# A change to a kernel

A Trainium2 kernel in raw Bass. Each change is traced through the code before it is run; then its result is given, and at the end why.

## The inputs

From the reference program:

~~~python
D_MODEL = 1024
BATCH = 1
SEQ = 1024
DEPTH = 2
DEC_BATCH = 1
DEC_SEQ = 32
PAST_LEN = 1024
CHUNK = 64
QBLOCK = 128
D_MIX = D_MODEL
M_HEADS = 8
M_DK = 64
M_DV = 64
M_WIDTH = M_HEADS * M_DV
A_HEADS = 8
NOPE_DIM = 64
ROPE_DIM = 32
V_DIM = 64
A_WIDTH = A_HEADS * V_DIM
Q_RANK = 256
KV_RANK = 256
ROPE_THETA = 10000.0
D_FF = -(-8 * D_MODEL // (3 * 256)) * 256
RMS_EPS = 1e-6
F_BIAS_INIT = 3.0
ATTN_SCALE = (NOPE_DIM + ROPE_DIM) ** -0.5
IN_SIZES = (M_HEADS * M_DK, M_HEADS * M_DK, M_WIDTH, M_WIDTH, 2 * M_HEADS, Q_RANK, KV_RANK, ROPE_DIM)
D_IN = 2 * M_HEADS * M_DK + 2 * M_WIDTH + 2 * M_HEADS + Q_RANK + KV_RANK + ROPE_DIM
kernel_name = "hymba_mlstm_mla_streaming_step"
_drawn_inputs = setup_inputs
def setup_inputs(seed: int = 0) -> dict:
    key = jax.random.key(seed)
    ks = jax.random.split(key, 24)
    f32 = jnp.float32
    def nrm(k, shape, scale):
        return jax.random.normal(k, shape, f32) * scale
    def gain(k, shape):
        return 1.0 + 0.05 * jax.random.normal(k, shape, f32)
    b_gates = jnp.concatenate([nrm(ks[8], (DEPTH, M_HEADS), 0.1),
                               F_BIAS_INIT + nrm(ks[9], (DEPTH, M_HEADS), 0.5)], axis=-1)
    return {
        "x_prompt": nrm(ks[0], (BATCH, SEQ, D_MODEL), 1.0),
        "x_sample": nrm(ks[1], (DEC_BATCH, DEC_SEQ, D_MODEL), 1.0),
        "cache_ckv": nrm(ks[2], (DEPTH, DEC_BATCH, PAST_LEN, KV_RANK), 1.0),
        "cache_krope": nrm(ks[3], (DEPTH, DEC_BATCH, PAST_LEN, ROPE_DIM), 1.0),
        "state_mlstm_C": nrm(ks[4], (DEPTH, DEC_BATCH, M_HEADS, M_DK, M_DV), 0.5),
        "state_mlstm_n": nrm(ks[5], (DEPTH, DEC_BATCH, M_HEADS, M_DK), 0.5),
        "state_mlstm_m": nrm(ks[6], (DEPTH, DEC_BATCH, M_HEADS), 1.0),
        "g_pre_mix": gain(ks[10], (DEPTH, D_MODEL)),
        "g_post_mix": gain(ks[11], (DEPTH, D_MODEL)),
        "g_pre_ffn": gain(ks[12], (DEPTH, D_MODEL)),
        "g_post_ffn": gain(ks[13], (DEPTH, D_MODEL)),
        "w_in": nrm(ks[7], (DEPTH, D_MODEL, D_IN), D_MODEL ** -0.5),
        "b_gates": b_gates,
        "g_mlstm_head": gain(ks[14], (DEPTH, M_WIDTH)),
        "g_q_norm": gain(ks[15], (DEPTH, Q_RANK)),
        "w_uq": nrm(ks[16], (DEPTH, Q_RANK, A_HEADS * (NOPE_DIM + ROPE_DIM)), Q_RANK ** -0.5),
        "g_kv_norm": gain(ks[17], (DEPTH, KV_RANK)),
        "w_ukv": nrm(ks[18], (DEPTH, KV_RANK, A_HEADS * (NOPE_DIM + V_DIM)), KV_RANK ** -0.5),
        "w_out": nrm(ks[19], (DEPTH, D_MIX, D_MODEL), D_MIX ** -0.5),
        "w_ffn_in": nrm(ks[20], (DEPTH, D_MODEL, 2 * D_FF), D_MODEL ** -0.5),
        "w_ffn_out": nrm(ks[21], (DEPTH, D_FF, D_MODEL), D_FF ** -0.5),
    }
def setup_inputs(seed=0):
    import zlib
    import numpy as np
    out = dict(_drawn_inputs(seed))
    spreads = {}
    factors = {'g_q_norm': 4.183}
    for name, (base, spread) in spreads.items():
        noise = np.random.default_rng([zlib.crc32(name.encode()), seed]).standard_normal(out[name].shape)
        drawn = base * np.exp(spread * noise) if base else spread * noise
        out[name] = jnp.asarray(drawn.astype(out[name].dtype))
    for name, factor in factors.items():
        out[name] = (out[name] * factor).astype(out[name].dtype)
    return out
~~~

## The kernel

This version passes the check below. Parts that the changes do not touch are left out, as marked.

~~~python
from contextlib import ExitStack
import concourse.bass as bass
from concourse import mybir
F32 = mybir.dt.float32
F32R = mybir.dt.float32r
ALU = mybir.AluOpType
ACT = mybir.ActivationFunctionType
AX = mybir.AxisListType.X
P = 128
D = 1024
KT = D // P
SEQ, DEC, PAST = 1024, 32, 1024
T = SEQ + DEC
NG = 3
TG = T // NG
LAYERS = 2
HEADS, HD = 8, 64
PAIRS = HEADS // 2
ROPE = 32
RANK = 256
# ... lines 21 to 26 left out
KEYS = T + PAST
HB = HD + 1
SLAB = 1024
BANK = 512
# ... lines 31 to 41 left out
SET_PAIRS, SET_OUT, SET_FFN = 1, (21, 0), (25, 4)
SET_USES = (91, 70)
TILES = 161
TILE_PAIRS, TILE_LATENT, TILE_OUT, TILE_FFN = 1, 17, 21, 29
NORMS = 6
# ... lines 47 to 51 left out
BLOCKS = [(_kt, _kt * P, 512) for _kt in range(4)] + [(_kt, max(512, _kt * P), SEQ) for _kt in range(8)]
# ... lines 53 to 55 left out
def encoder_step(nc, a, o):
    with ExitStack() as ctx:
        base = -(-nc.sbuf_base // 32) * 32
        room = (nc.sbuf_usable_end - base) // 32 * 32
        ctx.enter_context(nc.sbuf_tensor("arena", [P, room // 4], F32))
        place = [0]
        def home(name, col, cols, dt=F32, rows=P):
            return nc.alloc_sbuf_tensor_at(name, [rows, cols], dt, offset=base + 4 * col)
# ... lines 64 to 68 left out
        def sem(name):
            return ctx.enter_context(nc.semaphore(name))
        X = sb("residual", KT * T)
        Y = sb("branch", KT * T)
        STAGE = place[0]
# ... lines 74 to 77 left out
        W2 = sb("work", 2 * T)
        SS = sb("sum_squares", T)
        RS = sb("rstd", T)
        N4COL = place[0]
        N4 = sb("gates_by_token", CH * 32)
        UCOL = place[0]
        UROW = sb("b_minus_m", TP, rows=8)
        TRIG = home("trig", UCOL, T)[64:128, :]
        IDN = sb("identity", P)
        ONES = sb("ones", P)
# ... lines 88 to 96 left out
        SMALL = sb("small", 64)
# ... lines 98 to 100 left out
        PS = ctx.enter_context(nc.psum_tensor("acc", [P, 8 * BANK], F32))
        x_spill = nc.dram_tensor("x_spill", [P, KT * T], F32, kind="Internal").ap()
        def bank(b, w, rows=(0, P), off=0):
            return PS[rows[0]:rows[1], b * BANK + off:b * BANK + off + w]
        def pset(s, rows=(0, P)):
            return PS[rows[0]:rows[1], 3 * s * BANK:3 * (s + 1) * BANK].rearrange("p (n c) -> p n c", n=3)[:, :, 0:TG]
        def by(ap, n):
            return ap.rearrange("p (n c) -> p n c", n=n)
# ... lines 109 to 112 left out
        def xt(k):
            return X[:, k * T:(k + 1) * T]
        def yt(k):
            return Y[:, k * T:(k + 1) * T]
        QT, KTT, VT, OM = X[:, 0:TP], X[:, TP:2 * TP], X[:, 2 * TP:3 * TP], X[:, 3 * TP:3 * TP + T]
        KW = X[:, 4 * TP:5 * TP]
        VX = X[:, 5 * TP:5 * TP + CH * 2 * HB]
        C0 = 5 * TP + CH * 2 * HB
        CS = X[:, C0:C0 + 11 * 2 * HB]
        def cs(c, rows=(0, P), cols=(0, 2 * HB)):
            return X[rows[0]:rows[1], C0 + c * 2 * HB + cols[0]:C0 + c * 2 * HB + cols[1]]
        def gt(i, c0=0, c1=TP):
            return Y[0:8, i * TP + c0:i * TP + c1]
        G4 = 5 * TP
        QTS = (QT, Y[:, 4 * T:4 * T + TP])
        KTS = (KTT, Y[:, 4 * T + TP:4 * T + 2 * TP])
# ... lines 129 to 136 stand in the diff
        CQH, CQL = home("cq_hi", STAGE, 2 * T, F32R), home("cq_lo", STAGE + 2 * T, 2 * T, F32R)
        CKH, CKL = home("ckv_hi", STAGE + 4 * T, 2 * T, F32R), home("ckv_lo", STAGE + 6 * T, 2 * T, F32R)
        HEAD0, HEAD1 = STAGE + 8 * T, STAGE + 8 * T + 4 * SEQ
        QH = [home(f"q_hi{i}", c, SEQ, F32R) for i, c in enumerate((HEAD0, HEAD1))]
        QL = [home(f"q_lo{i}", c + SEQ, SEQ, F32R) for i, c in enumerate((HEAD0, HEAD1))]
        KH = [home(f"k_hi{i}", c + 2 * SEQ, SEQ, F32R) for i, c in enumerate((HEAD0, HEAD1))]
# ... lines 143 to 152 stand in the diff
        PTT = Y[:, 4 * T:4 * T + 2048]
        QS, PT9 = home("sample_q", N4COL, 256), home("sample_p_new", N4COL, 256)
        KRF = Y[64:96, 6 * T:6 * T + KEYS]
        KRRAW = 7 * T
        VN = X[:, 0:8 * 768]
        QF = X[0:96, 6144:6144 + SEQ]
        KF = X[0:64, 7168:7168 + SEQ], W2[0:64, T:T + SEQ]
        WUKT = W2[0:64, 0:2048]
        PR = [SS[:, 0:BANK], SS[:, BANK:2 * BANK], RS[:, 0:BANK], RS[:, BANK:2 * BANK]]
# ... lines 162 to 164 left out
        raw_free = [sem("raw_free0"), sem("raw_free1")]
        slab_ready = [sem(f"slab_ready{i}") for i in range(3)]
        slab_free = [sem(f"slab_free{i}") for i in range(3)]
        tile_done = sem("tile_done")
        emptied = [sem("set_emptied0"), sem("set_emptied1")]
# ... lines 170 to 176 stand in the diff
        gate_exps, gate_turned, gates_ready = sem("gate_exps"), sem("gate_turned"), sem("gates_ready")
        m_stored = sem("m_stored")
        mixer_cleared = sem("mixer_cleared")
        state_loaded, state_stored, states_ready = sem("state_loaded"), sem("state_stored"), sem("states_ready")
        chain_done, vx_tail, kv_turned, vx_ready, kw_ready, upd_ready = sem("chain_done"), sem("vx_tail"), sem("kv_turned"), sem("vx_ready"), sem("kw_ready"), sem("upd_ready")
        u_split, u_ready, pt_ready = sem("u_split"), sem("u_ready"), sem("pt_ready")
# ... lines 183 to 185 left out
        cache_loaded, rows_known = sem("cache_loaded"), sem("rows_known")
        lat_scaled, lat_hi, lat_ready = sem("lat_scaled"), sem("lat_hi"), sem("lat_ready")
        cache_turned, cache_taken, new_taken = sem("cache_turned"), sem("cache_taken"), sem("new_taken")
        kr_mul, kr_turned, kr_full = sem("kr_mul"), sem("kr_turned"), sem("kr_full")
# ... lines 190 to 213 left out
        def _(sp):
# ... lines 215 to 225 left out
            for l in range(LAYERS):
                one = bass.ds(l, 1)
                sp.wait_ge(raw_free[0], l * RAW_USES[0] + 1)
                g = RAW[:, 0:SLAB].rearrange("p (k c) -> p k c", k=KT)
                for dst, src, n in ((0, COL_G, 8), (32, COL_G + 8, 8), (64, COL_KR, 32), (96, COL_KR + 16, 16), (112, COL_KR, 16)):
                    sp.dma_start(g[:, :, dst:dst + n], w_in[one, :, :, src:src + n].rearrange("l p k c -> (l p) k c")).then_inc(gate_raw_landed, 16)
# ... lines 232 to 246 left out
                for p in range(PAIRS - 1):
                    for i in range(3):
                        pair_slab(p + 1, i)
                    sp.wait_ge(chain_done, l * PAIRS + p + 1)
# ... lines 251 to 254 left out
                sp.wait_ge(chain_done, (l + 1) * PAIRS)
                latent_slab(3)
                store_states(PAIRS - 1)
                for k in range(2):
                    sp.wait_ge(raw_free[k], l * RAW_USES[k] + RAW_UQ[k] + 1)
                    hs = RAW[:, k * SLAB:(k + 1) * SLAB].rearrange("p (h c) -> p h c", h=HEADS)
                    for dst, src, n in ((0, 0, 96), (96, 80, 16), (112, 64, 16)):
                        sp.dma_start(hs[:, :, dst:dst + n], w_uq[one, :, k, :, src:src + n].rearrange("l p h c -> (l p) h c")).then_inc(uq_landed[k], 16)
# ... lines 263 to 287 left out
        def _(pool):
# ... lines 289 to 291 left out
            def split(l, slot, use, landed, count, to=None, to_use=None):
# ... lines 293 to 297 left out
                pool.tensor_tensor(hi, raw, ONES[:, 0:1].broadcast_to([P, SLAB]), ALU.mult)
# ... lines 299 to 305 left out
                    pool.wait_ge(hi_ready, (l * 2 + i) * KT + k + 1)
                    pool.tensor_tensor(HL[:, k * T:(k + 1) * T], yt(k), HH[:, k * T:(k + 1) * T], ALU.subtract).then_inc(h_ready_pool, 1)
            with pool.Fori(0, LAYERS) as l:
                split(l, 0, 0, gate_raw_landed, (l + 1) * 16 * 5)
                before_norm(l, 0)
# ... lines 311 to 324 stand in the diff
                    for e in range(2):
                        raw = RAW[:, k * SLAB:(k + 1) * SLAB].rearrange("p (h s c) -> p s h c", s=2, h=HEADS)[:, e]
                        hi, lo = wide(WKH[:, k * SLAB:(k + 1) * SLAB])[:, e], wide(WKL[:, k * SLAB:(k + 1) * SLAB])[:, e]
                        pool.tensor_tensor(hi, raw, ONES[:, 0:1].unsqueeze(2).broadcast_to([P, HEADS, HD]), ALU.mult)
                        pool.drain()
# ... lines 330 to 332 left out
                places = IDN[96:112, 96:104].unsqueeze(2).broadcast_to([16, 8, 64])
                column = lambda c: RC[96:112, c:c + 1].unsqueeze(2).broadcast_to([16, 8, 64])
                def constant_rows(i):
                    pool.tensor_tensor(chunk(KH[i], 0), column(0), column(0), ALU.mult)
                    pool.tensor_tensor(chunk(KH[i], 1), places, column(0), ALU.add)
# ... lines 338 to 340 left out
                    pool.tensor_tensor(chunk(QH[i], 0), places, column(1), ALU.mult)
                    pool.tensor_tensor(chunk(QH[i], 1), column(2), column(2), ALU.mult)
# ... lines 343 to 346 left out
                    pool.tensor_tensor(KL[i][64:96], KRF[:, 0:SEQ], KH[i][64:96], ALU.subtract)
# ... lines 348 to 360 left out
                pool.wait_ge(lat_ready, l * 4 + 4)
                pool.wait_ge(new_taken, l + 1)
                one32 = ONES[:, 0:1].unsqueeze(2).broadcast_to([P, 32, HD])
                pool.tensor_tensor(VN.rearrange("p (j c) -> p j c", c=192)[:, :, 64:128], one32, one32, ALU.mult).then_inc(v_ones, 1)
# ... lines 365 to 386 left out
        def _(pe):
# ... lines 388 to 393 left out
            def wait_set(l, s, use):
                pe.wait_ge(emptied[s], l * SET_USES[s] + use + 1)
# ... lines 396 to 423 left out
            def mean_square(l, i, summed, count, total=SS):
                pe.wait_ge(summed, count)
                for n in range(NG):
                    mm = pe.matmul(bank(n, TG), ONES[:, :], total[:, n * TG:(n + 1) * TG], start=True, stop=True)
                mm.then_inc(ms_ready, 1)
            def sum_squares(l, i):
                for k in range(KT):
# ... lines 431 to 434 left out
                    mm.then_inc(sq_added if k < KT - 1 else ms_ready, 1)
# ... lines 436 to 446 left out
            with pe.Fori(0, LAYERS) as l:
                sum_squares(l, 0)
                mm = product(l, 0, 0, 0, 0, ready=h_tile(l, 0))
                mm.then_inc(tile_done, 1)
                pe.drain().then_inc(slab_free[0], 1)
                def fill(p, a, b):
                    for t in range(a, b):
# ... lines 454 to 456 left out
                        if k == KT - 1:
                            mm.then_inc(tile_done, 1)
                def mlstm(p, par):
# ... lines 460 to 467 left out
                    pe.transpose(bank(7, P, off=P), KTS[par][:, last], IDN[:, :]).then_inc(kv_turned, 1)
# ... lines 469 to 487 left out
                    pe.wait_ge(u_split, l + 1)
                    pe.wait_ge(states_ready, u + 1)
                    u_rows(0)
                    for g in range(3):
# ... lines 492 to 519 left out
                        for c in range(CG):
                            mm = pe.transpose(bank(6, P, off=c * P), HBUF[:, c * P:(c + 1) * P], IDN[:, :])
# ... lines 522 to 526 left out
                for c in range(CH):
                    mm = pe.transpose(PS[:, 3 * BANK + c * P:3 * BANK + (c + 1) * P], X[:, G4 + c * P:G4 + (c + 1) * P], IDN[:, :])
                for j in range(PAIRS):
                    mm = pe.matmul(bank(6, CH, off=j * CH), SEL[:, j * P:(j + 1) * P], SMALL[0:8, 40:40 + CH], start=True, stop=True)
                mm.then_inc(gate_turned, 1)
                fill(0, 2 * KT, 4 * KT)
                pe.drain().then_inc(slab_free[1], 1)
                pe.wait_ge(gates_ready, l + 1)
                mlstm(0, 0)
                mlstm(1, 1)
# ... lines 537 to 552 stand in the diff
                    h, k = j // 2, j % 2
                    out, src = PS[0:64, 3 * BANK + j * P:3 * BANK + (j + 1) * P], RAW[:, k * SLAB + h * P:k * SLAB + h * P + 64]
                    if j == 0:
                        pe.matmul(out, src, IDN[:, :], start=True, stop=True)
# ... lines 557 to 566 stand in the diff
                            w, x = slice(k * SLAB + h * P, k * SLAB + (h + 1) * P), slice(k * T + n * BANK, k * T + (n + 1) * BANK)
                            mm = three(bank(n, BANK), SH[:, w], SL[:, w], CQH[:, x], CQL[:, x], k == 0, k == 1)
                    mm.then_inc(q_proj, 1)
                    if h == HEADS - 1:
                        pe.drain().then_inc(slab_free[0], 1)
                        pe.drain().then_inc(slab_free[1], 1)
                def k_pair(p):
                    for n in range(2):
                        for k in range(2):
                            w, x = slice(k * SLAB + p * P, k * SLAB + (p + 1) * P), slice(k * T + n * BANK, k * T + (n + 1) * BANK)
                            mm = three(bank(n, BANK), WKH[:, w], WKL[:, w], CKH[:, x], CKL[:, x], k == 0, k == 1)
# ... lines 578 to 580 left out
                    for j in range(j0, j1):
                        i, k0, k1 = MAX_BLOCKS[j]
                        if j >= len(banks):
                            pe.wait_ge(smax_taken, hd * NM + j - len(banks) + 1)
                        pe.matmul(bank(banks[j % len(banks)], k1 - k0), QH[i2][0:MROWS, i * P:(i + 1) * P], KH[i2][0:MROWS, k0:k1], start=True, stop=True)                          .then_inc(smax_ready, 1)
# ... lines 586 to 592 stand in the diff
                q_head(0)
                for h in range(HEADS):
                    for k in range(2):
                        w, x = slice(k * SLAB + h * P, k * SLAB + (h + 1) * P), slice(k * T + SEQ, k * T + T)
                        mm = three(bank(2, DEC, off=h * DEC), SH[:, w], SL[:, w], CQH[:, x], CQL[:, x], k == 0, k == 1)
# ... lines 598 to 600 left out
                for c in range(CH):
                    w = P if c < CH - 1 else DEC
# ... lines 603 to 605 left out
                    for j in range(2):
                        pe.transpose(bank(b, P, (0, w), j * P), X[:, (2 + j) * T + c * P:(2 + j) * T + c * P + w], IDN[:, :])
                    pe.transpose(bank(b, ROPE, (0, w), 2 * P), KRF[:, c * P:c * P + w], IDN[64:96, 64:96]).then_inc(nat_turned, 1)
                pe.wait_ge(sq_nope, l + 1)
                for h in range(HEADS):
                    for k in range(2):
                        mm = pe.matmul(bank(7, DEC, off=k * 256 + h * DEC), WUKT[:, (2 * h + k) * P:(2 * h + k + 1) * P],
                                       QS[0:64, h * DEC:(h + 1) * DEC], start=True, stop=True)
                mm.then_inc(absorbed, 1)
                pe.wait_ge(lat_ready, l * 4 + 4)
                pe.wait_ge(wkv_ready, (l + 1) * 2)
                for kt in range(8):
                    b = 3 + kt % 4
                    if kt >= 4:
                        pe.wait_ge((v_even, v_odd)[kt % 2], l * 4 + (kt - 4) // 2 + 1)
                    else:
                        pe.wait_ge(nat_staged, l * CH + (9 if kt == 0 else kt + 5))
# ... lines 623 to 650 left out
                for e in range(2):
# ... lines 652 to 656 left out
                    pe.transpose(PS[0:DEC, at + SEQ:at + SEQ + P], src[:, 0:DEC], IDN[:, :]).then_inc(ss_turned, 1)
# ... lines 658 to 677 left out
                def scores(h, b):
                    hd, i2 = l * HEADS + h, h % 2
                    kt, q0, q1 = BLOCKS[b]
# ... lines 681 to 688 left out
                def mixed(h, b):
                    hd = l * HEADS + h
                    kt, q0, q1 = BLOCKS[b]
# ... lines 692 to 700 left out
                    pe.matmul(PS[:, 6 * BANK + q0:6 * BANK + q1], VN[:, v:v + P], PR[b % 4][:, 0:q1 - q0], start=kt == 0,
                              stop=kt == (3 if b < NHALF else 7)).then_inc(pv_done, 1)
# ... lines 703 to 727 left out
                with pe.Fori(0, KT // 2) as m:
                    product(l, 0, SLAB_OUT[0] + m, 0, SET_OUT[0] + m, ready=lambda k: pe.wait_ge(mix_ready, l * KT + k + 1)).then_inc(tile_done, 1)
                    product(l, 1, SLAB_OUT[1] + m, 1, SET_OUT[1] + m, frees=(0,)).then_inc(tile_done, 1)
# ... lines 731 to 733 left out
                def inner(step, s, set_use, frees, ready=None):
                    slot, use = step
                    product(l, slot, use, s, set_use, frees, ready).then_inc(tile_done, 1)
                def outer(g, slots, s0, set_uses, frees):
# ... lines 738 to 740 left out
                    for m in range(KT):
# ... lines 742 to 753 left out
                        mm.then_inc(tile_done, 1)
# ... lines 755 to 781 left out
        def _(act):
            def square(l, i, k, src):
                act.activation(W2[:, (k % 2) * T:(k % 2 + 1) * T], src, ACT.Square).then_inc(sq_ready, 1)
# ... lines 785 to 790 left out
            def rstd(l, i, width, out=RS):
                act.wait_ge(ms_ready, l * NORMS + i + 1)
                act.activation(by(out[:, 0:T], 3), pset(0), ACT.Ln, bias=CONST[:, 0:1], scale=1.0 / width)
                act.drain()
                act.activation(out[:, 0:T], out[:, 0:T], ACT.Exp, scale=-0.5).then_inc(rs_ready, 1)
            def hi_of_h(l, i):
                for k in range(KT):
                    act.wait_ge(scaled, l * 2 * KT + i * KT + k + 1)
                    act.activation(HH[:, k * T:(k + 1) * T], yt(k), ACT.Copy).then_inc(hi_ready, 1)
            act.dma_start(IDN[:, :], a["identity"]).then_inc(const_loaded, 16)
# ... lines 801 to 807 left out
            act.dma_start(W2[0:DEC, 0:D], a["x_sample"][0, :, :]).then_inc(x_loaded[4], 16)
            with nc.allow_non_contiguous_dma("gains, once"):
# ... lines 810 to 813 left out
                act.dma_start(by(GM[:, :], LAYERS), a["g_mlstm_head"].rearrange("l (k p) -> p l k", p=P),
# ... lines 815 to 826 left out
                act.dma_start(ONES[:, :], a["ones"]).then_inc(const_loaded, 16)
                act.dma_start(SMALL[:, :], a["zeros"]).then_inc(const_loaded, 16)
                act.dma_start(TRIG, a["trig"]).then_inc(const_loaded, 16)
            act.wait_ge(const_loaded, CONSTS)
            with act.Fori(0, LAYERS) as l:
                one = bass.ds(l, 1)
                act.preload_act_table_set("natural_log_exp_and_others")
                squares_of_x(l, 0, x_ready)
# ... lines 835 to 847 stand in the diff
                        act.activation(by(dst[:, 0:T], 3), pset(0), func, scale=scale).then_inc(emptied[0], 1)
                act.wait_ge(f_ready, l + 1)
                act.activation(gt(3, 0, T), gt(2, 0, T), ACT.Exp)
                act.drain()
# ... lines 852 to 855 left out
                act.activation(SMALL[0:8, 40:40 + CH], SMALL[0:8, 30:30 + CH], ACT.Exp)
                act.activation(X[0:8, G4:G4 + TP], gt(1), ACT.Exp).then_inc(gate_exps, 1)
                act.activation(X[32:40, G4:G4 + TP], gt(4), ACT.Exp).then_inc(gate_exps, 1)
                act.activation(X[64:72, G4:G4 + TP], gt(2), ACT.Exp, scale=-1.0).then_inc(gate_exps, 1)
                act.activation(X[96:104, G4:G4 + TP], gt(0), ACT.Copy).then_inc(gate_exps, 1)
                with nc.allow_non_contiguous_dma("last m of each head"):
                    act.dma_start(o["m_prompt"][one, 0, :].rearrange("l h -> h l"), SMALL[0:8, 7:8], allow_slow_non_contiguous=True).then_inc(m_stored, 16)
                    act.dma_start(o["m_sample"][one, 0, :].rearrange("l h -> h l"), SMALL[0:8, 8:9], allow_slow_non_contiguous=True).then_inc(m_stored, 16)
                def mlstm(p, par):
                    u = l * PAIRS + p
# ... lines 866 to 869 left out
                    act.activation(vx[:, CH - 1:CH], bank(7, P).rearrange("p (c h e) -> p c h e", c=1, h=2), ACT.Copy).then_inc(vx_tail, 1)
                    act.activation(vx[:, 0:CH - 1], PS[:, 3 * BANK:5 * BANK].rearrange("p (c h e) -> p c h e", c=CH - 1, h=2), ACT.Copy).then_inc(vx_ready, 1)
                    def exps(g):
# ... lines 873 to 875 left out
                        for h in range(2):
                            for c in range(CG):
                                q = PTG[g % 2][:, (3 * h + c) * P:(3 * h + c + 1) * P]
                                j = (g * CG + c) * 32 + 24 + h
                                bias = N4[:, j + 2 * p:j + 2 * p + 1] if isinstance(p, int) else N4[:, bass.ds(j + 2 * p, 1)]
# ... lines 881 to 883 left out
                    for h in range(2):
                        r, j = (64 * h, 64 * h + 64), HB * h
                        act.dma_start(cs(10, r, (j, j + HD)), a["state_mlstm_C"][one, 0, bass.ds(2 * p + h, 1), :, :].rearrange("l h d e -> (l h d) e"))\
                           .then_inc(state_loaded, 16)
                        act.dma_start(cs(10, r, (j + HD, j + HB)), a["state_mlstm_n"][one, 0, bass.ds(2 * p + h, 1), :].rearrange("l h d -> (l h d)").unsqueeze(1))\
                           .then_inc(state_loaded, 16)
                    for g in range(3):
# ... lines 891 to 896 left out
                        act.activation(SMALL[:, 48:54], SMALL[:, 48:54], ACT.Ln, bias=CONST[:, 0:1], scale=1.0 / HD)
                        act.drain()
                        act.activation(SMALL[:, 48:54], SMALL[:, 48:54], ACT.Exp, scale=-0.5).then_inc(rr_ready, 1)
                        fill(p + 1, 1 - par, f + 4, f + 8)
                    fill(p + 1, 1 - par, 30, 32)
                fill(0, 0, KT, 4 * KT)
                mlstm(0, 0)
                mlstm(1, 1)
# ... lines 905 to 926 stand in the diff
                def q_nope_part(h):
                    hd = l * HEADS + h
                    act.wait_ge(q_proj, hd + 1)
                    if h:
                        act.wait_ge(q_split, hd)
                    act.activation(QF[0:64], PS[0:64, 0:SEQ], ACT.Copy).then_inc(q_nope, 1)
                def q_hi_part(h):
                    act.drain()
                    act.wait_ge(qf_ready, l * HEADS + h + 1)
                    act.activation(QH[h % 2][0:96], QF, ACT.Copy).then_inc(qhi_ready, 1)
                def k_hi_part(h):
                    act.wait_ge(kf_ready, l * HEADS + h + 1)
                    act.activation(KH[h % 2][0:64], KF[h % 2], ACT.Copy).then_inc(khi_ready, 1)
                q_nope_part(0)
                act.wait_ge(sq_proj, l + 1)
                act.activation(QS[0:64, :], bank(2, 256, (0, 64)), ACT.Copy).then_inc(sq_nope, 1)
                act.wait_ge(kr_full, l + 1)
                act.activation(KH[0][64:96], KRF[:, 0:SEQ], ACT.Copy).then_inc(krope_hi, 1)
                for c in range(CH):
                    w = P if c < CH - 1 else DEC
                    act.wait_ge(nat_turned, l * CH + c + 1)
                    act.activation(NAT[0:w, c * 288:(c + 1) * 288], bank(3 + c % 4, 288, (0, w)), ACT.Copy).then_inc(nat_staged, 1)
# ... lines 949 to 952 left out
                act.dma_start(o["new_ckv_prompt"][one, 0, :, :].rearrange("l (c t) e -> t (l c) e", t=P), rows[:, :, 0:RANK]).then_inc(nat_stored, 16)
                act.dma_start(o["new_krope_prompt"][one, 0, :, :].rearrange("l (c t) e -> t (l c) e", t=P), rows[:, :, RANK:288]).then_inc(nat_stored, 16)
                act.dma_start(o["new_ckv_sample"][one, 0, :, :].rearrange("l t c -> (l t) c"), NAT[0:DEC, last:last + RANK]).then_inc(nat_stored, 16)
                act.dma_start(o["new_krope_sample"][one, 0, :, :].rearrange("l t c -> (l t) c"), NAT[0:DEC, last + RANK:last + 288]).then_inc(nat_stored, 16)
                v4 = VN.rearrange("p (t j c) -> p t j c", t=8, j=PAIRS)
                act.wait_ge(lat_ready, l * 4 + 4)
                act.wait_ge(new_taken, l + 1)
                for kt in range(0, 8, 2):
                    act.wait_ge(v_proj, l * 8 + kt + 1)
                    src = bank(3 + kt % 4, BANK).rearrange("p (j e c) -> p j e c", j=PAIRS, e=2)
                    act.activation(v4[:, kt, :, 0:64], src[:, :, 0], ACT.Copy)
                    act.activation(v4[:, kt, :, 128:192], src[:, :, 1], ACT.Copy).then_inc(v_even, 1)
                k_hi_part(0)
                for e in range(2):
                    act.wait_ge(ss_max, l * 2 + e + 1)
                    act.activation(by((SS, RS)[e][:, 0:T], 3), pset(1 - e), ACT.Exp, bias=SMALL[:, 22 + e:23 + e], scale=SCALE,
                                   accum_out=SMALL[:, 24 + e:25 + e]).then_inc(ss_exp, 1)
                act.wait_ge(ss_turned, l * 2 + 2)
                act.activation(PTT.rearrange("p (t c) -> p t c", t=8)[:, :, P:2 * P], by(PS[:, 0:SEQ], 8), ACT.Copy)
                act.activation(PT9[0:DEC, P:2 * P], bank(2, P, (0, DEC)), ACT.Copy).then_inc(pt_second, 1)
                act.wait_ge(ss_mixed, l + 1)
                act.activation(OCH[:, :], bank(7, 512), ACT.Copy).then_inc(oc_hi, 1)
# ... lines 975 to 981 left out
                for h in range(HEADS):
                    hd, n = l * HEADS + h, h + 1
                    for b in range(NB):
                        kt, q0, q1 = BLOCKS[b]
# ... lines 986 to 993 left out
                        if n == 1 and b == 3:
                            act.wait_ge(attn_out, l + 1)
                            act.wait_ge(nat_stored, (l + 1) * 64)
                            act.activation(KH[1][64:96], KRF[:, 0:SEQ], ACT.Copy).then_inc(krope_hi, 1)
# ... lines 998 to 1006 left out
                act.dma_start(X[:, :], x_spill).then_inc(x_back, 16)
                for k in range(KT):
                    act.activation(HH[:, k * T:(k + 1) * T], yt(k), ACT.Copy).then_inc(mix_hi, 1)
                with act.Fori(0, KT // 2) as m:
                    for i in range(2):
                        act.wait_ge(emptied[i], l * SET_USES[i] + SET_OUT[i] + m + 2)
# ... lines 1013 to 1018 left out
                act.wait_ge(tile_done, l * TILES + TILE_FFN + 1)
                act.activation(by(W2[:, 0:T], 3), pset(0), ACT.Silu).then_inc(emptied[0], 1)
                with act.Fori(0, FG - 1) as g:
                    base = l * TILES + TILE_FFN + 12 * g
                    act.wait_ge(tile_done, base + 3)
                    act.wait_ge(ff_ready, (l * FG + g) * 2 + 1)
                    act.activation(by(W2[:, T:2 * T], 3), pset(0), ACT.Silu).then_inc(emptied[0], 1)
                    act.wait_ge(tile_done, base + 5)
                    act.activation(by(W2[:, 0:T], 3), pset(0), ACT.Silu).then_inc(emptied[0], 1)
                act.wait_ge(tile_done, l * TILES + TILE_FFN + 12 * (FG - 1) + 3)
                act.wait_ge(ff_ready, (l * FG + FG - 1) * 2 + 1)
                act.activation(by(W2[:, T:2 * T], 3), pset(0), ACT.Silu).then_inc(emptied[0], 1)
# ... lines 1031 to 1037 left out
            for c in range(CH):
                act.wait_ge(out_staged, c + 1)
                if c < CH - 1:
                    act.dma_start(o["y_prompt"][0, c * P:(c + 1) * P, :], Y[:, c * D:(c + 1) * D]).then_inc(out_stored, 16)
                else:
                    act.dma_start(o["y_sample"][0, :, :], W2[0:DEC, 0:D]).then_inc(out_stored, 16)
            act.wait_ge(out_stored, 16 * CH)
            act.wait_ge(m_stored, 32 * LAYERS)
            act.wait_ge(state_stored, 16 + 128 * PAIRS * LAYERS)
            act.wait_ge(nat_stored, 64 * LAYERS)
        @block.vector
        def _(dve):
            def add_square(l, i, k, n):
                dve.drain()
                dve.wait_ge(sq_ready, (l * 4 + i) * KT + k + 1)
                dve.tensor_tensor(SS[:, :], SS[:, :], W2[:, n * T:(n + 1) * T], ALU.add).then_inc(sq_added, 1)
            def normed(l, i, norm):
                dve.wait_ge(rs_ready, l * NORMS + norm + 1)
# ... lines 1056 to 1067 left out
            def residual(l, norm, gain, signal):
                dve.wait_ge(rs_ready, l * NORMS + norm + 1)
                for k in range(KT):
# ... lines 1071 to 1073 left out
                    dve.tensor_tensor(xt(k), xt(k), yt(k), ALU.add).then_inc(signal, 1)
            for s in range(2):
                dve.memset(SH[:, s * SLAB:(s + 1) * SLAB].bitcast(F32), 0.0).then_inc(slab_free[s], 1)
                dve.memset(RS[:, 32 + 8 * s:40 + 8 * s], 0.0).then_inc(emptied[s], 1)
            dve.memset(RH[:, 2 * T:2 * T + SLAB].bitcast(F32), 0.0).then_inc(slab_free[2], 1)
            dve.memset(RS[:, 0:8], 0.0).then_inc(mout_done, 1)
            dve.memset(RS[:, 16:24], 0.0).then_inc(state_stored, 16)
# ... lines 1081 to 1091 left out
            dve.memset(SMALL[0:8, 60:61], 0.0).then_inc(rows_known, 1)
            for c in range(CH):
# ... lines 1094 to 1096 left out
                dve.tensor_copy(X[:, :].rearrange("p (k c) -> p k c", k=KT)[:, :, c * P:c * P + w], src).then_inc(in_taken, 1)
            dve.drain()
            dve.memset(RS[:, 24:32], 0.0).then_inc(x_ready, KT)
            with dve.Fori(0, LAYERS) as l:
# ... lines 1101 to 1104 left out
                dve.wait_ge(tile_done, l * TILES + 1)
# ... lines 1106 to 1108 left out
                dve.tensor_copy(g3(1), pset(0, (32, 40))).then_inc(emptied[0], 1)
# ... lines 1110 to 1112 left out
                dve.scalar_tensor_tensor(out=gt(2, 0, T), in0=gt(1, 0, T), scalar=-1.0, in1=gt(1, 0, T), op0=ALU.mult, op1=ALU.min).then_inc(f_ready, 1)
# ... lines 1114 to 1143 left out
                dve.memset(SMALL[0:8, 60:61], 0.0).then_inc(args_ready, 1)
# ... lines 1145 to 1148 left out
                dve.tensor_tensor(ULO[:, :], UROW[:, :], UHI[:, :], ALU.subtract).then_inc(u_split, 1)
# ... lines 1150 to 1154 left out
                dve.memset(SMALL[0:8, 60:61], 0.0).then_inc(gates_ready, 1)
# ... lines 1156 to 1161 left out
                dve.memset(SMALL[0:8, 60:61], 0.0).then_inc(mixer_cleared, 1)
                def mlstm(p, par):
# ... lines 1164 to 1173 left out
                    dve.tensor_tensor(kw[:, CH - 1:CH], bank(7, P, off=P).rearrange("p (c h e) -> p c h e", c=1, h=2),
                                      per_token(1, CH - 1, CH, HD), ALU.mult).then_inc(kw_ready, 1)
                    dve.wait_ge(upd_ready, u + 1)
                    dve.wait_ge(state_stored, u * 128 + 16)
                    dve.tensor_tensor(X[:, C0 + 2 * HB:C0 + 10 * 2 * HB].rearrange("p (g c e) -> p g c e", g=3, c=3),
                                      PS[:, 3 * BANK:6 * BANK].rearrange("p (g r) -> p g r", g=3)[:, :, 0:6 * HB].rearrange("p g (c e) -> p g c e", c=3),
                                      BM[:, :].unsqueeze(1).unsqueeze(1).broadcast_to([P, 3, 3, 2 * HB]), ALU.mult).then_inc(states_ready, 1)
# ... lines 1181 to 1190 left out
                    for g in range(3):
# ... lines 1192 to 1204 left out
                        dve.scalar_tensor_tensor(out=r6, in0=den, scalar=-1.0, in1=den, op0=ALU.mult, op1=ALU.max)
# ... lines 1206 to 1209 left out
                        dve.reciprocal(SMALL[:, 32:38], SMALL[:, 32:38])
                        dve.drain()
                        wide = lambda ap: ap.rearrange("p (c h) -> p c h", c=3).unsqueeze(3).broadcast_to([P, 3, 2, HD])
                        dve.tensor_tensor(c6(HBUF), c6(T1)[:, :, :, 0:HD], wide(SMALL[:, 32:38]), ALU.mult)
                        dve.drain()
                        dve.tensor_tensor(SQ, HBUF, HBUF, ALU.mult)
                        dve.drain()
                        dve.tensor_reduce(SMALL[:, 48:54], SQ.rearrange("p (c e) -> p c e", c=6), AX, ALU.add).then_inc(ms_head, 1)
                        dve.wait_ge(rr_ready, n + 1)
                        dve.tensor_tensor(c6(HBUF), c6(HBUF), wide(SMALL[:, 48:54]), ALU.mult).then_inc(hn_ready, 1)
                        dve.wait_ge(ht_ready, n + 1)
                        w = 384 if g < 2 else 256 + DEC
                        dve.scalar_tensor_tensor(out=Y[:, ds(p * T + g * 384, w)], in0=bank(6, w), scalar=GM[:, bass.ds(l * PAIRS + p, 1)],
                                                 in1=OMS[par][:, g * 384:g * 384 + w], op0=ALU.mult, op1=ALU.mult).then_inc(mout_done, 1)
                        if g == 0:
                            chain(CH - 1, CH)
                            dve.memset(SMALL[0:8, 60:61], 0.0).then_inc(chain_done, 1)
                mlstm(0, 0)
# ... lines 1228 to 1236 stand in the diff
                        t = X[:, (2 * i + j) * T:(2 * i + j + 1) * T]
                        dve.scalar_tensor_tensor(out=t, in0=t, scalar=GC[:, bass.ds(l * 4 + 2 * i + j, 1)], in1=LRS[i][:, 0:T],
                                                 op0=ALU.mult, op1=ALU.mult).then_inc(lat_scaled, 1)
                def latent_lo(i):
                    for j in range(2):
                        dve.wait_ge(lat_hi, l * 4 + 2 * i + j + 1)
# ... lines 1243 to 1256 stand in the diff
                    hd = l * HEADS + h
                    dve.wait_ge(q_proj, hd + 1)
                    dve.tensor_tensor(W2[64:128, T:T + SEQ], PS[64:128, 0:SEQ], TRIG[:, 0:SEQ], ALU.mult).then_inc(q_rope, 1)
                    dve.drain()
                    if h:
                        dve.wait_ge(q_split, hd)
                    dve.tensor_tensor(QF[64:96], W2[64:96, T:T + SEQ], W2[96:128, T:T + SEQ], ALU.add).then_inc(qf_ready, 1)
                def k_parts(p):
                    dve.wait_ge(k_proj, l * PAIRS + p + 1)
                    if p:
                        dve.wait_ge(k_split, l * HEADS + 2 * p)
                    for e in range(2):
                        dve.tensor_copy(KF[e], PS[64 * e:64 * e + 64, 0:SEQ]).then_inc(kf_ready, 1)
                def max_parts(h, j0, j1, banks):
                    for j in range(j0, j1):
                        i, k0, k1 = MAX_BLOCKS[j]
                        col = MAXT[:, 8 + i:9 + i] if k0 == 0 else SMALL[:, 26 + i:27 + i]
                        dve.wait_ge(smax_ready, (l * HEADS + h) * NM + j + 1)
                        dve.tensor_reduce(col, bank(banks[j % len(banks)], k1 - k0), AX, ALU.max).then_inc(smax_taken, 1)
                def max_whole():
                    dve.drain()
                    dve.tensor_tensor(MAXT[:, 12:16], MAXT[:, 12:16], SMALL[:, 30:34], ALU.max).then_inc(max_ready, 1)
                def max_rows(h, b):
                    dve.wait_ge(m_turned, l * HEADS + h + 1)
                    dve.tensor_tensor(by(QH[h % 2][96:112], 8), bank(b, P, (0, 16)).unsqueeze(1).broadcast_to([16, 8, P]),
                                      DM[:, :].unsqueeze(2).broadcast_to([16, 8, P]), ALU.mult).then_inc(m_ready, 1)
                dve.wait_ge(state_stored, (l + 1) * PAIRS * 128 + 16)
# ... lines 1284 to 1289 left out
                dve.tensor_tensor(QS[64:96, :], W2[64:96, T:T + 256], W2[96:128, T:T + 256], ALU.add).then_inc(sq_rope, 1)
# ... lines 1291 to 1295 left out
                for kt in range(1, 8, 2):
                    dve.wait_ge(v_proj, l * 8 + kt + 1)
                    src = bank(3 + kt % 4, BANK).rearrange("p (j e c) -> p j e c", j=PAIRS, e=2)
                    dve.tensor_copy(v4[:, kt, :, 0:64], src[:, :, 0])
                    dve.tensor_copy(v4[:, kt, :, 128:192], src[:, :, 1]).then_inc(v_odd, 1)
                k_parts(0)
                for e in range(2):
# ... lines 1303 to 1305 left out
                    dve.tensor_scalar(SMALL[:, 22 + e:23 + e], SMALL[:, 20 + e:21 + e], -SCALE, None, ALU.mult).then_inc(ss_max, 1)
                for e in range(2):
# ... lines 1308 to 1311 left out
                    dve.tensor_scalar(p, p, SMALL[:, 26 + e:27 + e], None, ALU.mult).then_inc(ss_probs, 1)
# ... lines 1313 to 1316 left out
                dve.tensor_copy(PT9[0:DEC, 0:P], bank(5, P, (0, DEC))).then_inc(pt_first, 1)
# ... lines 1318 to 1326 left out
                def finish(h, e):
# ... lines 1328 to 1330 left out
                    dve.tensor_tensor(Y[r, at:at + BANK], PS[r, (6 + e) * BANK:(7 + e) * BANK], W2[r, e * BANK:(e + 1) * BANK], ALU.mult).then_inc(prompt_out, 1)
# ... lines 1332 to 1352 left out
                with dve.Fori(0, KT // 2) as m:
                    for i in range(2):
                        dve.wait_ge(tile_done, l * TILES + TILE_OUT + 2 * m + i + 1)
                        dve.tensor_copy(by(Y[:, bass.ds((2 * m + i) * T, T)], 3), pset(i)).then_inc(emptied[i], 1)
# ... lines 1357 to 1365 left out
                def inner(g, j, tile, gate_emptied):
                    w, f = slice(j * T, (j + 1) * T), slice(j * T, (j + 1) * T)
                    dve.wait_ge(tile_done, tile + 1)
                    dve.wait_ge(emptied[0], gate_emptied)
                    dve.tensor_tensor(by(W2[:, w], 3), pset(1), by(W2[:, w], 3), ALU.mult).then_inc(emptied[1], 1)
# ... lines 1371 to 1373 left out
                    dve.tensor_tensor(RL[:, f], W2[:, w], RH[:, f], ALU.subtract).then_inc(ff_ready, 1)
                def outer(tile, s0, last=False):
                    for m in range(KT):
                        s = (s0 + m) % 2
                        dve.wait_ge(tile_done, tile + m + 1)
                        dve.tensor_tensor(by(yt(m), 3), pset(s), by(yt(m), 3), ALU.add).then_inc(emptied[s], 1)
# ... lines 1380 to 1448 left out
~~~

## The check

Each version is built for the chip and then run in the instruction-level simulator with its race detector on. The run must end, and the outputs must be finite and agree with the reference within bounds. A version can fail by a data race, a semaphore race, a deadlock, NaN or inf, wrong values, a read of memory that it has not written, or a refusal by the build. The simulator fills memory that was never written with NaN and refuses most reads of bytes that still belong to an earlier tile.

## Change 1, to the kernel above

~~~diff
--- before.py
+++ after.py
@@ -129,8 +129,6 @@
         OMS = (OM, RS)
         PTG = (W2[:, 0:6 * P], Y[:, 4 * T + 2 * TP:4 * T + 2 * TP + 6 * P])
         WT = W2[:, 6 * P:12 * P]
-        LSQ = (W2[:, 0:T], W2[:, T:2 * T]), (X[:, 4 * T:5 * T], RS[:, :])
-        LSUM = SS, X[:, 4 * T:5 * T]
         LRS = RS, W2[:, 0:T]
         T1 = W2[:, 12 * P:12 * P + 3 * 2 * HB]
         HBUF, SQ = SS[:, 0:3 * P], SS[:, 3 * P:6 * P]
@@ -143,10 +141,11 @@
         KL = [home(f"k_lo{i}", c + 3 * SEQ, SEQ, F32R) for i, c in enumerate((HEAD0, HEAD1))]
         NAT, QA = home("latent_rows", HEAD1, CH * 288), home("sample_absorbed", HEAD1 + CH * 288, 512)
         OCH, OCL = home("sample_latent_hi", HEAD1 + CH * 288, 512, F32R), home("sample_latent_lo", HEAD1 + CH * 288 + 512, 512, F32R)
-        CKN = home("cache_krope_rows", HEAD1 + 4 * SEQ, 256)
         W0 = STAGE + 16 * T
         WKH, WKL = home("w_ukv_hi", W0, 2 * SLAB, F32R), home("w_ukv_lo", W0 + 2 * SLAB, 2 * SLAB, F32R)
         CN = home("cache_ckv_rows", W0 + 4 * SLAB, 2048)
+        LSQ = X[:, 4 * T:5 * T], home("cq_square", W0 + 2560, T), W2[:, 0:T], W2[:, T:2 * T]
+        CKN = home("cache_krope_rows", W0 + 2560 + T, 256)
         UHI, ULO = home("u_hi", W0, TP, F32R, 8), home("u_lo", W0 + TP, TP, F32R, 8)
         IDR, CMR = home("identity_r", W0 + 2 * TP, P, F32R), home("causal_r", W0 + 2 * TP + P, P, F32R)
         CT = Y[:, 4 * T:6 * T]
@@ -170,7 +169,7 @@
         x_ready, x_spilled, x_back = sem("x_ready"), sem("x_spilled"), sem("x_back")
         in_turned, in_taken = sem("in_turned"), sem("in_taken")
         sq_ready, sq_added = sem("sq_ready"), sem("sq_added")
-        csq_ready, csq_added = sem("csq_ready"), sem("csq_added")
+        csq_ready = sem("csq_ready")
         ms_ready, rs_ready = sem("ms_ready"), sem("rs_ready")
         scaled, hi_ready, h_ready, h_ready_pool = sem("scaled"), sem("hi_ready"), sem("h_ready"), sem("h_ready_pool")
         f_ready, softplus_ready, args_ready = sem("f_ready"), sem("softplus_ready"), sem("args_ready")
@@ -311,14 +310,15 @@
                 with pool.Fori(0, PAIRS) as p:
                     for i in range(4):
                         plain_split(l, i % 2, RAW_PAIRS[i % 2] + 2 * p + i // 2, 1 - i % 2)
+                pool.wait_ge(u_split, l + 1)
+                pool.tensor_tensor(Y[64:128, KRRAW:KRRAW + T], Y[64:128, KRRAW:KRRAW + T], TRIG, ALU.mult).then_inc(kr_mul, 1)
+                pool.drain()
                 for i in range(4):
                     plain_split(l, i % 2, RAW_LATENT[i % 2] + i // 2, 1 - i % 2)
                 for k in range(2):
                     split(l, k, RAW_UQ[k], uq_landed[k], (l + 1) * 48, k, SLAB_UQ[k])
-                pool.wait_ge(tile_done, l * TILES + TILE_OUT)
-                pool.wait_ge(csq_added, l * 2 + 1)
-                pool.tensor_tensor(W2[64:128, T:2 * T], Y[64:128, KRRAW:KRRAW + T], TRIG, ALU.mult).then_inc(kr_mul, 1)
-                pool.drain()
+                pool.wait_ge(lat_ready, l * 4 + 2)
+                pool.wait_ge(kr_full, l + 1)
                 wide = lambda t: t.rearrange("p (s h c) -> p s h c", s=2, h=HEADS)
                 for k in range(2):
                     pool.wait_ge(raw_landed[k], (l * RAW_PLAIN + RAW_UKV[k] - (2 - k) + 1) * 16)
@@ -537,16 +537,27 @@
                 mlstm(2, 0)
                 mlstm(PAIRS - 1, 1)
                 pe.wait_ge(mout_done, l * PAIRS * 3 + PAIRS * 3 + 1)
-                mean_square(l, 1, csq_added, l * 2 + 1)
                 pe.wait_ge(cache_loaded, (l + 1) * 32)
-                for kt in range(2):
+                for t in range(8):
+                    mm = pe.transpose(PS[0:ROPE, 5 * BANK + t * P:5 * BANK + (t + 1) * P], CKN[:, t * ROPE:(t + 1) * ROPE], IDN[:, :])
+                mm.then_inc(kr_turned, 1)
+                def cache_half(kt, b):
                     for t in range(8):
-                        mm = pe.transpose(PS[:, 3 * BANK + (kt * 8 + t) * P:3 * BANK + (kt * 8 + t + 1) * P],
-                                          CN[:, t * 256 + kt * P:t * 256 + (kt + 1) * P], IDN[:, :])
-                mm.then_inc(cache_turned, 1)
+                        mm = pe.transpose(PS[:, b * BANK + t * P:b * BANK + (t + 1) * P], CN[:, t * 256 + kt * P:t * 256 + (kt + 1) * P], IDN[:, :])
+                    mm.then_inc(cache_turned, 1)
+                def latent_squares(i):
+                    for j in range(2):
+                        pe.wait_ge(csq_ready, l * 4 + 2 * i + j + 1)
+                        for n in range(NG):
+                            mm = pe.matmul(bank(n, TG), ONES[:, :], LSQ[2 * i + j][:, n * TG:(n + 1) * TG], start=j == 0, stop=j == 1)
+                    mm.then_inc(ms_ready, 1)
+                cache_half(0, 3)
+                latent_squares(0)
+                pe.wait_ge(kr_full, l + 1)
+                cache_half(1, 5)
                 pe.wait_ge(rs_ready, l * NORMS + 2)
-                mean_square(l, 2, csq_added, l * 2 + 2, LSUM[1])
-                pe.wait_ge(cache_taken, l + 1)
+                latent_squares(1)
+                pe.wait_ge(cache_taken, (l + 1) * 2)
                 for k in range(2):
                     pe.wait_ge(raw_landed[k], (l * RAW_PLAIN + RAW_UKV[k] - (2 - k) + 1) * 16)
                 for j in range(2 * HEADS):
@@ -557,10 +568,6 @@
                     else:
                         mm = pe.transpose(out, src, IDN[:, :])
                 mm.then_inc(wuk_turned, 1)
-                pe.wait_ge(rs_ready, l * NORMS + 3)
-                for t in range(8):
-                    mm = pe.transpose(PS[0:ROPE, t * P:(t + 1) * P], CKN[:, t * ROPE:(t + 1) * ROPE], IDN[:, :])
-                mm.then_inc(kr_turned, 1)
                 def q_head(h):
                     for n in range(2):
                         for k in range(2):
@@ -586,7 +593,7 @@
                 def turn_max(h, b):
                     pe.wait_ge(max_ready, l * HEADS + h + 1)
                     pe.transpose(bank(b, P, (0, 16)), MAXT[:, :], IDN[:, :]).then_inc(m_turned, 1)
-                pe.wait_ge(kr_full, l + 1)
+                pe.wait_ge(rs_ready, l * NORMS + 3)
                 pe.wait_ge(lat_ready, l * 4 + 2)
                 wait_slab(l, 0, SLAB_UQ[0])
                 wait_slab(l, 1, SLAB_UQ[1])
@@ -835,13 +842,17 @@
                 act.dma_start(x_spill, X[:, :]).then_inc(x_spilled, 16)
                 act.dma_start(CN[:, :].rearrange("p (t c) -> p t c", t=8),
                               a["cache_ckv"][one, 0, :, :].rearrange("l (t p) c -> p (l t) c", p=P)).then_inc(cache_loaded, 16)
+                act.dma_start(CKN[:, :].rearrange("p (t c) -> p t c", t=8),
+                              a["cache_krope"][one, 0, :, :].rearrange("l (t p) c -> p (l t) c", p=P)).then_inc(cache_loaded, 16)
                 rstd(l, 0, D)
                 hi_of_h(l, 0)
                 def fill(p, par, a, b):
                     for i in range(a // KT, b // KT):
                         act.wait_ge(tile_done, l * TILES + TILE_PAIRS + 4 * p + i + 1)
-                        if isinstance(p, int) and p == PAIRS:
+                        if p == PAIRS:
                             dst, func, scale = X[:, i * T:(i + 1) * T], ACT.Copy, 1.0
+                            if i < 2:
+                                act.activation(by(LSQ[i], 3), pset(0), ACT.Square).then_inc(csq_ready, 1)
                         else:
                             dst, func, scale = ((QTS[par], ACT.Copy, 1.0), (KTS[par], ACT.Copy, HD ** -0.5), (VT, ACT.Copy, 1.0),
                                                 (OMS[par], ACT.Sigmoid, 1.0))[i]
@@ -905,22 +916,22 @@
                 mlstm(2, 0)
                 mlstm(PAIRS - 1, 1)
                 act.wait_ge(mout_done, (l + 1) * PAIRS * 3 + 1)
-                act.dma_start(CKN[:, :].rearrange("p (t c) -> p t c", t=8),
-                              a["cache_krope"][one, 0, :, :].rearrange("l (t p) c -> p (l t) c", p=P)).then_inc(cache_loaded, 16)
                 act.drain()
-                for i in range(2):
-                    for j in range(2):
-                        act.activation(LSQ[i][j], X[:, (2 * i + j) * T:(2 * i + j + 1) * T], ACT.Square).then_inc(csq_ready, 1)
-                act.wait_ge(csq_added, l * 2 + 2)
+                for j in range(2, 4):
+                    act.activation(LSQ[j], X[:, j * T:(j + 1) * T], ACT.Square).then_inc(csq_ready, 1)
                 rstd(l, 1, RANK, LRS[0])
-                act.wait_ge(cache_turned, l + 1)
-                act.activation(CT.rearrange("p (k c) -> p k c", k=2)[:, :, DEC:T], by(PS[:, 3 * BANK:7 * BANK], 2), ACT.Copy).then_inc(cache_taken, 1)
-                for i in range(2):
-                    if i == 1:
-                        rstd(l, 2, RANK, LRS[1])
+                def cache_half(kt, b):
+                    act.wait_ge(cache_turned, l * 2 + kt + 1)
+                    act.activation(CT[:, kt * T + DEC:(kt + 1) * T], PS[:, b * BANK:b * BANK + PAST], ACT.Copy).then_inc(cache_taken, 1)
+                def latent_hi(i):
                     for j in range(2):
                         act.wait_ge(lat_scaled, l * 4 + 2 * i + j + 1)
                         act.activation((CQH, CKH)[i][:, j * T:(j + 1) * T], X[:, (2 * i + j) * T:(2 * i + j + 1) * T], ACT.Copy).then_inc(lat_hi, 1)
+                cache_half(0, 3)
+                latent_hi(0)
+                rstd(l, 2, RANK, LRS[1])
+                cache_half(1, 5)
+                latent_hi(1)
                 act.wait_ge(wuk_turned, l + 1)
                 act.activation(WUKT, PS[0:64, 3 * BANK:7 * BANK], ACT.Copy).then_inc(wuk_taken, 1)
                 act.wait_ge(state_stored, (l + 1) * PAIRS * 128 + 16)
@@ -1228,9 +1239,6 @@
                 mlstm(1, 1)
                 mlstm(2, 0)
                 mlstm(PAIRS - 1, 1)
-                for i in range(2):
-                    dve.wait_ge(csq_ready, l * 4 + 2 * i + 2)
-                    dve.tensor_tensor(LSUM[i][:, 0:T], LSQ[i][0], LSQ[i][1], ALU.add).then_inc(csq_added, 1)
                 def scale_latent(i):
                     dve.wait_ge(rs_ready, l * NORMS + 2 + i)
                     for j in range(2):
@@ -1243,14 +1251,15 @@
                         dve.tensor_tensor((CQL, CKL)[i][:, j * T:(j + 1) * T], X[:, (2 * i + j) * T:(2 * i + j + 1) * T],
                                           (CQH, CKH)[i][:, j * T:(j + 1) * T], ALU.subtract).then_inc(lat_ready, 1)
                 dve.wait_ge(kr_mul, l + 1)
-                dve.tensor_tensor(KRF[:, 0:T], W2[64:96, T:2 * T], W2[96:128, T:2 * T], ALU.add)
+                dve.tensor_tensor(KRF[:, 0:T], Y[64:96, KRRAW:KRRAW + T], Y[96:128, KRRAW:KRRAW + T], ALU.add)
+                dve.drain()
+                dve.wait_ge(kr_turned, l + 1)
+                dve.tensor_copy(KRF[:, T:KEYS], PS[0:ROPE, 5 * BANK:5 * BANK + PAST])
+                dve.drain()
+                dve.memset(SMALL[0:8, 60:61], 0.0).then_inc(kr_full, 1)
                 scale_latent(0)
                 latent_lo(0)
                 scale_latent(1)
-                dve.wait_ge(kr_turned, l + 1)
-                dve.tensor_copy(KRF[:, T:KEYS], PS[0:ROPE, 0:PAST])
-                dve.drain()
-                dve.memset(SMALL[0:8, 60:61], 0.0).then_inc(kr_full, 1)
                 latent_lo(1)
                 dve.tensor_copy(CT.rearrange("p (k c) -> p k c", k=2)[:, :, 0:DEC], by(X[:, 2 * T:4 * T], 2)[:, :, SEQ:T]).then_inc(new_taken, 1)
                 def q_rope_part(h):
~~~

### Trace

1. The diff, hunk by hunk.
- Names: `LSQ` becomes `X[:, 4T:5T]`, `cq_square` at W0+2560 (T columns), `W2[0:T]`, `W2[T:2T]`. `LSUM` goes. `CKN` moves to W0+2560+T.
- `csq_added` is removed.
- Pool: the `kr_mul` product moves up, in place on `Y[64:128, KRRAW..]`, behind `u_split`. The w_ukv split now waits for `lat_ready` and `kr_full`.
- PE: `mean_square` becomes `latent_squares` (banks 0-2, accumulating over j). The `CKN` turn moves first, into banks 5-6. The cache halves go to banks 3-4 and 5-6.
- PE before `q_head(0)`: waits for `rs_ready` l*6+3 in place of `kr_full`.
- ACT: the `CKN` load moves to the start of the layer. `fill` squares tiles 0 and 1 out of PSUM. The later part squares only j=2,3 and copies the cache in halves.
- DVE: the sums go. The rope add reads `Y`, and `kr_full` comes before `scale_latent(0)`.

2. Addresses. T = 1056 and CH = 9, so TP = 1152. `UHI` and `ULO` take W0..W0+2304, `IDR` and `CMR` end at W0+2560. `cq_square` is W0+2560..3616 and `CKN` W0+3616..3872. Both lie inside `WKL` (W0+2048..4096) and below `CN` (W0+4096). Can `WKL` be written too early? Pool waits for `lat_ready` l*4+2, which follows `rs_ready` and hence the first `latent_squares`, and for `kr_full`, which follows the PE turn of `CKN`. The same chain puts Pool's write after the mLSTM reads of `UHI` and `CMR`, because the Trainium skill says matmuls complete in program order. Closed.

3. `CKN` is loaded by DMA beside `CN`, and `cache_loaded` reaches (l+1)*32 only when both have landed, which is what PE waits for. One shared semaphore suffices, since the full sum is awaited. Closed.

4. `LSQ[0]` = X columns 4224..5280. It meets `KW` (4608..5760) and the tail of `OM` (3456..4512). When does ACT write it? In `mlstm(3, 1)` the loop over g calls `fill(p + 1, 1 - par, f + 4, f + 8)` after the reciprocal-root step. Tile 0 is therefore squared in or after group 0's statistics. The DVE statistic for that group comes after `dve.wait_ge(upd_ready, u + 1)`, so PE has read `KW`. Pair 3 uses `RS` as its gate; `OM` served pair 2. The wait that brings ACT behind `ms_head` is in a left-out line, but `SMALL[:, 48:54]` is its input. No fault shows here.

5. `csq_ready` counts: tiles 0 and 1 give l*4+1 and l*4+2, then j=2,3 give l*4+3 and l*4+4. `latent_squares(0)` waits for +1 and +2, `latent_squares(1)` for +3 and +4. The values match, with ACT the only incrementer.

6. Banks 0-2. Are they free when `latent_squares(0)` writes? The four latent tiles all go through `pset(0)`, which is banks 0-2. ACT empties tile i=3 in the last `fill(p + 1, 1 - par, 30, 32)`: 30//8 = 3 and 32//8 = 4, so i = 3. This stands after the g loop, thus after the last `rr_ready` increment. It reads `pset(0)` with `act.activation(by(dst[:, 0:T], 3), pset(0), func, scale=scale)` and increments `emptied[0]`.

7. What holds PE until that read ends? PE's printed waits after `mlstm(PAIRS - 1, 1)` are `mout_done`, `cache_loaded`, then `csq_ready` l*4+1 and l*4+2.
- `mout_done` comes from DVE. Its last increment follows `rr_ready`, `hn_ready` and `ht_ready`. ACT gave that `rr_ready` before its fill of tile 3, so nothing here includes the tile 3 copy.
- `csq_ready` l*4+2 is the square of tile 1, two tiles earlier on ACT.
- `cache_loaded` was issued at the start of the layer.
- The turns into banks 5-6 and 3-4 carry no wait on ACT. `pe.wait_ge(kr_full, l + 1)` comes after `latent_squares(0)`, and it is a DVE signal anyway.
- `wait_set` for set 0 next belongs to `SET_OUT[0]` = 21, far later.

8. The old order: `mean_square(l, 1, csq_added, ...)` waited for DVE sums of squares that ACT made after `act.drain()`, following all four fills. That wait ordered banks 0-2 behind tile 3's copy. Both the sum and its wait went. The new `csq_ready` thresholds for i=0 are met during the fills and do not replace it.

9. Could timing or data dependency still order it? In layer 0, ACT reads tile 3 over 1056 columns. PE then does 16 transposes before its first write to bank 0. The distance may be enough in time, but no semaphore carries the edge. The two engines share no queue. The Trainium skill's PSUM page says the hardware does not arbitrate between a TensorE write and a ScalarE read of one bank and quadrant. PE's own fill of tile 3 supplies `tile_done`, which points from PE to ACT, the wrong way. The left-out lines inside PE's `mlstm` stand before or around the transposes of `HBUF`; a wait there for the emptying of the tile just filled is not shown.

10. Remaining places. Banks 5-6 are reused by `cache_half(1, 5)` only after `kr_full`, after DVE's read of the turned rope keys. `wuk_turned` writes banks 3-6 after `cache_taken` (l+1)*2. `q_head(0)` writes banks 0-1 after `rs_ready` l*6+3, which follows ACT's read of `pset(0)`. All close.

11. `LRS[1]` = `W2[0:T]` holds `LSQ[2]` first. `rstd(l, 2, ...)` waits for `ms_ready` l*6+3, the end of `latent_squares(1)`. `WUKT` overwrites `W2` after `latent_hi(1)` has waited for DVE's scaling. Closed.

12. Rope: Pool writes `Y[64:128, 7392:8448]`. `PTG[1]` ends at 6528+768 = 7296, so pair 3 does not touch it. DVE's add writes `KRF` 6336..7392 after its own mLSTM work. The second write at 7392 follows `dve.drain()`. The add's inputs start in quadrants 2 and 3, and an explicit drain follows, which ends the exposure that the VectorE page describes. Closed.

13. Deadlock: Pool gives `kr_mul` before the latent and uq splits. DVE then needs `kr_turned`, which PE gives before it waits for `kr_full`. ACT's `rstd(1)` needs only `latent_squares(0)`. The w_ukv load needs the raw slots, freed before Pool's new waits. No cycle.

14. Weighing: addresses, counts and progress hold. The one fault is the PE write to banks 0-2 by `latent_squares(0)`, unordered with ACT's copy of latent tile 3 from the same banks. It is missing on every schedule as an order, even where time happens to separate the two. The forecast is a data race in PSUM in the first layer.

Verdict before the run: it fails with a data race (chance of passing: 14 in 100).

### Result

The version failed with a data race.

~~~text
PsumBankConflict: PSUM bank conflict (core 0): PE WRITE(acc) and the earlier Activation READ(acc) both use PSUM bank 0, partitions 0-31, and nothing orders them: the earlier instruction is Activation instruction #204 and engine PE is only synchronized with Activation instructions through #203.
Prior Instruction I-7034 : ACT Activation wait:S[tile_done]>=R[Activation_tmp_7031] out=[dt.float32@residual_49_set+3168:[[8448, 128], [1, 1056]]] in=[dt.float32@acc_set:[[4096, 128], [512, 3], [1, 352]], 0, 1, 0] func=ActivationFunctionType.Copy  update:S[set_emptied0]++1
Current Instruction I-3437 :  PE Matmult wait:S[csq_ready]>=R[PE_tmp_1718] out=[dt.float32@acc_set:[[4096, 128], [1, 352]]] in=[dt.float32@residual_49_set+4224:[[8448, 128], [1, 352]], dt.float32@ones_65_set:[[128, 128], [1, 128]]] start_tensor_calc=True stop_tensor_calc=False tile_size=(128, 128) tile_position=(0, 0) 
~~~

## Trying a fix

Steps 6 to 9 found this. Activation I-7034, #204, is the latent tile 3 copy: its output starts at column 3168 = 3T. PE I-3437, the first matmul of `latent_squares(0)`, knows only through #203. A repair must make PE wait for that copy's `emptied[0]` increment.

~~~diff
--- before.py
+++ after.py
@@ -553,4 +553,5 @@
                     mm.then_inc(ms_ready, 1)
                 cache_half(0, 3)
+                wait_set(l, 0, SET_OUT[0])
                 latent_squares(0)
                 pe.wait_ge(kr_full, l + 1)
~~~

One gate tile, sixteen pair tiles and four latent tiles are 21 uses of set 0, and the initial increment makes 22. `wait_set` asks for l*91 + 22, the increment of the tile 3 copy. ACT reaches it without needing anything PE does later, so no deadlock follows. Later increments of the set come after PE's output products. The remaining risk is a second fault hidden behind this one, in the moved `CKN` load or the left-out lines. Chance of passing: 84 in 100.

The patched version passed the check.

The run confirms that one wait for `emptied[0]` l*91 + 22 closes the fault; the patched version was not run on a chip. It cures it and adds no order beyond the needed one: `cache_half(0, 3)` still runs ahead of the wait. "A repair must make PE wait for that copy's `emptied[0]` increment" is too strong: `csq_ready` l*4+3 comes from ACT after the copy and `act.drain()`, so a wait for it would also order the pair.

## Why change 1 failed

The rule comes from the message and from the Trainium skill's PSUM page: a TensorE write and a ScalarE read of one bank and quadrant are not arbitrated, so a semaphore has to order them. Before the change `csq_added` did so, because its sums needed squares that ACT issued after all fills. A chip can raise `PSUM_COLLISION` and return wrong data where the two overlap in time (not run).

The trace in hindsight. The forecast was right. Steps 6 to 8 decided it, and they hold.

Step 4's "Tile 0 is therefore squared in or after group 0's statistics" rested on left-out lines: `f` is not printed, and the lines before the statistics may hold another `fill`. Step 9's open doubt, a wait inside PE's left-out `mlstm` lines, is settled by the message: no such wait covers the copy.

The patched version passed with the moved buffers of steps 2 to 5 and the bank reuse of step 10, so the simulator finds no fault there and reports no second fault behind the first.

To carry over. When a change removes a wait that also held an engine back from a PSUM bank, find the last access to that bank by each other engine and check that a remaining order covers that very access, not only an earlier tile's.
